# A change to a kernel

A Trainium2 kernel in Tile for eight cores. Each change is traced through the code before it is run; then its result is given, and at the end why.

## The inputs

From the reference program:

~~~python
D_MODEL = 1024
BATCH = 1
SEQ = 256
DEPTH = 2
D_POOL = D_MODEL // 2
POOL_WINDOWS = (2, 4, 8, 16)
N_POOL_GROUPS = len(POOL_WINDOWS)
POOL_GROUP = D_POOL // N_POOL_GROUPS
D_ATTN = D_MODEL // 2
HEAD_DIM = 64
N_HEADS = D_ATTN // HEAD_DIM
DILATED_PATTERNS = ((128, 1), (512, 4), (2048, 16))
Q_BLOCK = 128
D_IN = D_POOL + 3 * D_ATTN
D_FF = 2816
N_EXPERTS = 8
TOP_K = 2
D_FF_EXPERT = 3584
EPS = 1e-6
N_DENSE = (DEPTH + 1) // 2
N_MOE = DEPTH // 2
kernel_name = "hybrid_pool_dilated_attn_moe_block"
_drawn_inputs = setup_float32
def setup_float32(seed: int = 0) -> dict:
    key = jax.random.key(0)
    ks = jax.random.split(key, 20)
    f32 = jnp.float32
    nrm = lambda k, shape, fan_in: jax.random.normal(k, shape, f32) * (fan_in ** -0.5)
    gain = lambda k, shape: 1.0 + 0.05 * jax.random.normal(k, shape, f32)
    return {
        "x": jax.random.normal(ks[0], (BATCH, SEQ, D_MODEL), f32),
        "norm_mix": gain(ks[1], (DEPTH, D_MODEL)),
        "w_in": nrm(ks[2], (DEPTH, D_MODEL, D_IN), D_MODEL),
        "w_pool": nrm(ks[3], (DEPTH, N_POOL_GROUPS, POOL_GROUP, POOL_GROUP), POOL_GROUP),
        "pool_scale": gain(ks[4], (DEPTH, D_POOL)),
        "attn_gain": gain(ks[5], (DEPTH, D_ATTN)),
        "w_out": nrm(ks[6], (DEPTH, D_MODEL, D_MODEL), D_MODEL),
        "norm_ffn": gain(ks[7], (DEPTH, D_MODEL)),
        "ffn_wg": nrm(ks[8], (N_DENSE, D_MODEL, D_FF), D_MODEL),
        "ffn_wu": nrm(ks[9], (N_DENSE, D_MODEL, D_FF), D_MODEL),
        "ffn_wd": nrm(ks[10], (N_DENSE, D_FF, D_MODEL), D_FF),
        "w_router": nrm(ks[11], (N_MOE, D_MODEL, N_EXPERTS), D_MODEL),
        "moe_wg": nrm(ks[12], (N_MOE, N_EXPERTS, D_MODEL, D_FF_EXPERT), D_MODEL),
        "moe_wu": nrm(ks[13], (N_MOE, N_EXPERTS, D_MODEL, D_FF_EXPERT), D_MODEL),
        "moe_wd": nrm(ks[14], (N_MOE, N_EXPERTS, D_FF_EXPERT, D_MODEL), D_FF_EXPERT),
        "final_norm": gain(ks[15], (D_MODEL,)),
    }
def setup_float32(seed=0):
    import zlib
    import numpy as np
    out = dict(_drawn_inputs(seed))
    spreads = {}
    factors = {}
    for name, (base, spread) in spreads.items():
        noise = np.random.default_rng([zlib.crc32(name.encode()), seed]).standard_normal(out[name].shape)
        drawn = base * np.exp(spread * noise) if base else spread * noise
        out[name] = __import__('jax').numpy.asarray(drawn.astype(out[name].dtype))
    for name, factor in factors.items():
        out[name] = (out[name] * factor).astype(out[name].dtype)
    return out
def setup_inputs():
    return {k: jnp.asarray(v).astype(jnp.bfloat16) for k, v in setup_float32(0).items()}
~~~

## The kernel

This version passes the check below. Lines that stand in the diff are not repeated here, as marked.

~~~python
import contextlib
import numpy as np
from concourse import mybir
import concourse.bass as bass
F32 = mybir.dt.float32
I32 = mybir.dt.int32
BF = mybir.dt.bfloat16
ACT = mybir.ActivationFunctionType
ALU = mybir.AluOpType
AX = mybir.AxisListType
# ... lines 11 to 16 stand in the diff
        "norm_ffn": (None, ALL),
        "ffn_wg": (None, None, ALL),
        "ffn_wu": (None, None, ALL),
        "ffn_wd": (None, ALL, None),
        "w_router": (None, ALL, None),
        "moe_wg": (None, ALL, None, None),
        "moe_wu": (None, ALL, None, None),
        "moe_wd": (None, ALL, None, None),
        "final_norm": (ALL,),
    }
def _mask_const():
    q = np.arange(256)[:, None]
    k = np.arange(256)[None, :]
    d = q - k
    c = np.zeros((256, 256))
    for window, dil in ((128, 1), (512, 4), (2048, 16)):
        c += (d >= 0) & (d % dil == 0) & (d // dil <= window // dil)
    m = np.where(c > 0, np.log(np.maximum(c, 1)), -1e30).astype(np.float32)
    return np.ascontiguousarray(m.reshape(2, 128, 256).transpose(1, 0, 2))
def _band_const():
    t = np.arange(256)
    out = np.zeros((8, 256, 256))
    for core in range(8):
        w = (2, 4, 8, 16)[core // 2]
        lo = np.maximum(t + 1 - w, 0)
        cnt = t + 1 - lo
        src = np.arange(256)[:, None]
        out[core] = ((src >= lo[None]) & (src <= t[None])) / cnt[None]
        out[core] -= np.eye(256)
    return np.ascontiguousarray(out.reshape(8, 2, 128, 256).transpose(0, 2, 1, 3)).astype(mybir.dt.np(BF))
def kernel(tc, ins, outs):
    nc = tc.nc
    out = outs[0]
    V, S, T, P = nc.vector, nc.scalar, nc.tensor, nc.gpsimd
    pid = nc.partition_id()
    npb = mybir.dt.np(BF)
    ident_d = nc.inline_tensor(np.eye(128).astype(npb), name="ident_c")
    mask_d = nc.inline_tensor(_mask_const(), name="mask_c")
    band_d = nc.inline_tensor(_band_const(), name="band_c")
    tri_d = nc.inline_tensor(np.triu(np.ones((128, 128)), 1).astype(npb), name="tri_c")
    iota_d = nc.inline_tensor((np.arange(256) - 1000).astype(np.float32), name="iota_c")
# ... lines 58 to 69 stand in the diff
                kw["tag"] = tag
            if bufs:
                kw["bufs"] = bufs
            return (p or main).tile(shape, dt, name=name, **kw)
# ... lines 74 to 113 stand in the diff
        for h in range(4):
            ld(out=fgu[:, 2 * h:2 * h + 2, 0], in_=ins["ffn_wg"][0, 256 * h:256 * h + 256].rearrange("(k p) f -> p k f", p=128))
            ld(out=fgu[:, 2 * h:2 * h + 2, 1], in_=ins["ffn_wu"][0, 256 * h:256 * h + 256].rearrange("(k p) f -> p k f", p=128))
        for h in range(2):
            ld(out=fwd[:, h], in_=ins["ffn_wd"][0, 128 * h:128 * h + 128])
        ld(out=fwd[0:96, 2], in_=ins["ffn_wd"][0, 256:352])
        load_win(1)
        load_mix(1)
        wr = sb([128, 8], BF, "wr")
        ld(out=wr[:], in_=ins["w_router"][0])
        gR = sb([128, 128], BF, "gR")
        ld(out=gR[:], in_=ins["norm_ffn"][1].partition_broadcast(128))
        fnR = sb([128, 128], BF, "fnR")
# ... lines 127 to 132 stand in the diff
        wgs, wus = [], []
        for g in range(NG):
            pair = []
            for nm in ("moe_wg", "moe_wu"):
# ... lines 137 to 153 stand in the diff
        onesb = sb([128, 128], BF, "onesb")
# ... lines 155 to 161 stand in the diff
            ssas[nm] = sb([128, 9, c], F32, f"ssa{nm}")
            P.memset(ssas[nm][:, 8:9], EPS)
        def rstd(ssa, c, nm):
            t = sb([128, c], F32, f"rt{nm}", tag="rt", bufs=2)
            V.tensor_reduce(t[:], ssa[:].rearrange("p r c -> p c r"), AX.X, ALU.add)
            rc = sb([128, c], F32, f"rc{nm}", tag="rc", bufs=3)
            P.tensor_tensor(rc[:], t[:], mhalf[:, 0:c], ALU.pow)
# ... lines 169 to 189 stand in the diff
                i2 = cc.remote_dma_broadcast_einops(hT[:], msg[:], remote_sem=cc.sems[1], repeat="R p f -> S p R f")
                cc.wait_inc(cc.sems[0], i1, acquire=[ssa[:, 0:8]])
                cc.wait_inc(cc.sems[1], i2, acquire=[hT[:]])
            return hT, rstd(ssa, 2, nm)
# ... lines 194 to 218 stand in the diff
                T.matmul(p_[:], qT[:, i], kT[:, 0:128 * (i + 1)], start=True, stop=True)
                psc.append(p_)
            pd = ps([128, 256], F32, "pd")
# ... lines 222 to 257 stand in the diff
            T.matmul(po[:, 128:256], vo[:, 0], pT[:, 1], start=True, stop=False)
            T.matmul(po[:, 128:256], vo[:, 1], pT[:, 2], start=False, stop=True)
            V.tensor_scalar(yT[64:128], po[64:128], gyf[64:128, l:l + 1], None, ALU.mult)
            S.activation(sq[64:128], po[64:128], ACT.Square)
# ... lines 262 to 270 stand in the diff
                i2 = cc.remote_dma_broadcast_einops(ssa[:, 0:8], ss[:], remote_sem=cc.sems[1], repeat="R p f -> S p R f")
# ... lines 272 to 278 stand in the diff
                sl = slice(64 * h, 64 * h + 64)
                for j in range(2):
                    for k in range(8):
                        T.matmul(p_[:, j], yA[sl, k, 128 * j:128 * j + 128], wout[l][sl, k], start=(k == 0), stop=(k == 7))
# ... lines 283 to 289 stand in the diff
            rec = sb([128, 8, 2, 128], BF, f"rs{nm}", tag="rs")
            with tc.collective(replica_groups=GROUPS, shared_outs=[rec[:]], sems=1) as cc:
                i1 = cc.remote_dma_broadcast_einops(
# ... lines 293 to 303 stand in the diff
            rh = sb([128, 2], F32, "rh", ep)
            V.tensor_scalar(rh[:], rc[:], 0.5, None, ALU.mult)
            rq = sb([128, 2], F32, "rq", ep)
            V.tensor_tensor(rq[:], rc[:], rh[:], ALU.mult)
            h = sb([128, 2, 352], BF, "hf", ep)
            hfT = sb([128, 3, 2, 128], BF, "hfT", ep)
            ysend = sb([128, 8, 2, 128], BF, "ysf", tag="ysend")
            pgu = []
            for j in range(2):
                pg = ps([128, 352], F32, "pg")
                pu = ps([128, 352], F32, "pu")
                for q, p_ in ((0, pg), (1, pu)):
                    for k in range(8):
                        T.matmul(p_[:], hT[:, k, 128 * j:128 * j + 128], fgu[:, k, q], start=(k == 0), stop=(k == 7))
# ... lines 318 to 324 stand in the diff
                pt = ps([128, 3, 128], BF, "pt")
                for f in range(3):
                    m = (128, 128, 96)[f]
                    T.transpose(pt[0:m, f], h[:, j, 128 * f:128 * f + m], ident[:])
                S.copy(hfT[:, 0:2, j], pt[:, 0:2])
                V.tensor_copy(hfT[0:96, 2, j], pt[0:96, 2])
                for q in range(2):
                    py = ps([128, 512], F32, "py")
                    for f in range(3):
                        m = (128, 128, 96)[f]
                        T.matmul(py[:], hfT[0:m, f, j], fwd[0:m, f, 512 * q:512 * q + 512], start=(f == 0), stop=(f == 2))
                    dst = ysend[:, 4 * q:4 * q + 4, j]
                    src = py[:].rearrange("p (s d) -> p s d", s=4)
                    if q:
                        V.tensor_copy(dst, src)
# ... lines 340 to 371 stand in the diff
            T.matmul(plp[:, j], mT[:, j], wr[:], start=True, stop=True)
        V.tensor_copy(pl[:, :, 0:8], plp[:])
        X = sb([128, 8, 2, 128], BF, "X", tag="rs")
        pla = sb([128, 8, 18], F32, "pla")
        with tc.collective(replica_groups=GROUPS, shared_outs=[X[:], pla[:]], sems=2) as cc:
            i1 = cc.remote_dma_broadcast_einops(X[:].rearrange("p r j d -> p r (j d)"), msg[:].rearrange("p j d -> p (j d)"), remote_sem=cc.sems[0], repeat="R p f -> S p R f")
            i2 = cc.remote_dma_broadcast_einops(pla[:], pl[:].rearrange("p j c -> p (j c)"), remote_sem=cc.sems[1], repeat="R p f -> S p R f")
            cc.wait_inc(cc.sems[0], i1, acquire=[X[:]])
            cc.wait_inc(cc.sems[1], i2, acquire=[pla[:]])
        lg = sb([128, 2, 9], F32, "lg")
        V.tensor_reduce(lg[:].rearrange("p j c -> p (j c)"), pla[:].rearrange("p r c -> p c r"), AX.X, ALU.add)
        me = sb([128, 2], F32, "me")
        V.tensor_scalar(me[:], lg[:, :, 8], EPS, None, ALU.add)
        rc = sb([128, 2], F32, "rce")
        P.tensor_tensor(rc[:], me[:], mhalf[:, 0:2], ALU.pow)
        top = sb([128, 2, 8], F32, "top")
        mk = sb([128, 2, 8], F32, "mk")
# ... lines 389 to 395 stand in the diff
        for j in range(2):
            T.matmul(pcn[:], onesb[:], mo[:, j:j + 1], start=(j == 0), stop=(j == 1))
        prk = ps([128, 2], F32, "prk")
        T.matmul(prk[:, 0:1], tri[:], mo[:, 0:1], start=True, stop=True)
        T.matmul(prk[:, 1:2], tri[:], mo[:, 1:2], start=True, stop=False)
        T.matmul(prk[:, 1:2], onesb[:], mo[:, 0:1], start=False, stop=True)
        cnt = sb([1, 2], I32, "cnt")
        V.tensor_scalar(cnt[:, 0:1], pcn[0:1], 1.0, 128.0, ALU.max, ALU.min)
# ... lines 404 to 475 stand in the diff
        for j in range(2):
            V.tensor_tensor(msg[:, j], x4[:, j], fnR[:], ALU.mult)
        A = sb([128, 8, 2, 128], BF, "A", tag="rs")
        ssa = ssas["o"]
        with tc.collective(replica_groups=GROUPS, shared_outs=[A[:], ssa[:, 0:8]], sems=2) as cc:
            i2 = cc.remote_dma_broadcast_einops(ssa[:, 0:8], ss[:], remote_sem=cc.sems[1], repeat="R p f -> S p R f")
            i1 = cc.remote_dma_broadcast_einops(A[:].rearrange("p r j d -> p r (j d)"), msg[:].rearrange("p j d -> p (j d)"), remote_sem=cc.sems[0], repeat="R p f -> S p R f")
            cc.wait_inc(cc.sems[1], i2, acquire=[ssa[:, 0:8]])
            cc.wait_inc(cc.sems[0], i1, acquire=[A[:]])
# ... lines 485 to 490 stand in the diff
~~~

## The check

Each version is built for the chip and then run in the instruction-level simulator with its race detector on. The run must end, and the outputs must be finite and agree with the reference within bounds. A version can fail by a data race, a semaphore race, a deadlock, NaN or inf, wrong values, a read of memory that it has not written, or a refusal by the build. The simulator fills memory that was never written with NaN and refuses most reads of bytes that still belong to an earlier tile. Tile gives a tile its slot at its first write; tiles of one tag take their slots in the order in which the code first writes them, while other ready work may be reordered; a deadlock over slots is found when the kernel is built.

## Change 1, to the kernel above

~~~diff
--- before.py
+++ after.py
@@ -11,6 +11,7 @@
 ALL = ("core_a", "core_b", "hbm")
 GROUPS = [list(range(8))]
 EPS = 1e-6
+NF = 14
 def input_shard_spec():
     return {
         "w_out": (None, None, ALL),
@@ -58,12 +59,19 @@
     st = contextlib.ExitStack()
     with st:
         main = st.enter_context(tc.sbuf_pool(name="main", bufs=1))
-        psum = st.enter_context(tc.psum_pool(name="ps", bufs=8))
+        psf = st.enter_context(tc.psum_pool(name="psf", bufs=1))
         wst = st.enter_context(tc.sbuf_pool(name="wst", bufs=1))
+        wp = st.enter_context(tc.sbuf_pool(name="work", bufs=1))
         early = st.enter_context(contextlib.ExitStack())
         ep = early.enter_context(tc.sbuf_pool(name="early", bufs=1))
+        pse = st.enter_context(contextlib.ExitStack())
+        cur = [pse.enter_context(tc.psum_pool(name="ps", bufs=7))]
+        junk = psf.tile([128, 512], F32, name="junk")
+        def fill(rhs, n):
+            for _ in range(n):
+                T.matmul(junk[:, 0:rhs.shape[-1]], ident[:], rhs, start=True, stop=True)
         def ps(shape, dt=F32, name="ps"):
-            return psum.tile(shape, dt, name=name, tag="ps")
+            return cur[0].tile(shape, dt, name=name, tag="ps")
         def sb(shape, dt, name, p=None, tag=None, bufs=None):
             kw = {}
             if tag:
@@ -74,40 +82,42 @@
         ld, ld2 = nc.sync.dma_start, nc.scalar.dma_start
         xo = sb([128, 2, 128], BF, "xo", ep)
         ld(out=xo[:], in_=ins["x"][0, :, bass.ds(pid * 128, 128)].rearrange("(j p) d -> p j d", p=128))
+        pv = V.partition_id()
         ident = sb([128, 128], BF, "ident")
         ld2(out=ident[:], in_=ident_d[:])
-        gm = sb([128, 2], BF, "gm", ep)
-        gf = sb([128, 1], BF, "gf", ep)
-        gy = sb([128, 2], BF, "gy", ep)
+        gm = sb([128, 2], BF, "gm", wp)
+        gf = sb([128, 1], BF, "gf", wp)
+        gy = sb([128, 2], BF, "gy", wp)
         with nc.allow_non_contiguous_dma(reason="gain columns"):
-            for l in range(2):
-                ld2(out=gm[:, l:l + 1], in_=ins["norm_mix"][l, bass.ds(pid * 128, 128)].rearrange("(p o) -> p o", o=1))
-            ld2(out=gf[:], in_=ins["norm_ffn"][0].rearrange("(p o) -> p o", o=1))
-            for l in range(2):
-                ld2(out=gy[0:64, l:l + 1], in_=ins["pool_scale"][l, bass.ds(pid * 64, 64)].rearrange("(p o) -> p o", o=1))
-                ld2(out=gy[64:128, l:l + 1], in_=ins["attn_gain"][l, bass.ds(pid * 64, 64)].rearrange("(p o) -> p o", o=1))
+            ld2(out=gm[:], in_=ins["norm_mix"][:, bass.ds(pid * 128, 128)].rearrange("l p -> p l"))
+        def load_gains():
+            with nc.allow_non_contiguous_dma(reason="gain columns"):
+                ld(out=gy[0:64], in_=ins["pool_scale"][:, bass.ds(pid * 64, 64)].rearrange("l p -> p l"))
+                ld(out=gy[64:128], in_=ins["attn_gain"][:, bass.ds(pid * 64, 64)].rearrange("l p -> p l"))
+                ld(out=gf[:], in_=ins["norm_ffn"][0].rearrange("(p o) -> p o", o=1))
         win, wpool, wout = [], [], []
         def load_win(l):
-            w = sb([128, 8, 320], BF, f"win{l}", ep)
+            w = sb([128, 8, 320], BF, f"win{l}", (ep, wp)[l], f"win{l}")
             wi = ins["w_in"][l].rearrange("(k p) c -> p k c", p=128)
             for i in range(3):
                 ld(out=w[:, :, 64 * i:64 * i + 64], in_=wi[:, :, bass.ds(pid * 64 + (512 + 512 * i), 64)])
             ld(out=w[:, :, 192:320], in_=wi[:, :, bass.ds((pid // 2) * 128, 128)])
             win.append(w)
         def load_mix(l):
-            wp = sb([128, 64], BF, f"wpool{l}", ep)
-            ld(out=wp[:], in_=ins["w_pool"][l].rearrange("g c e -> c g e")[:, bass.ds(pid // 2, 1), bass.ds((pid % 2) * 64, 64)].rearrange("c g e -> c (g e)"))
-            wpool.append(wp)
-            w = sb([128, 8, 128], BF, f"wout{l}", ep)
+            wpl = sb([128, 64], BF, f"wpool{l}", wp)
+            ld(out=wpl[:], in_=ins["w_pool"][l].rearrange("g c e -> c g e")[:, bass.ds(pid // 2, 1), bass.ds((pid % 2) * 64, 64)].rearrange("c g e -> c (g e)"))
+            wpool.append(wpl)
+            w = sb([128, 8, 128], BF, f"wout{l}", (ep, wp)[l], f"wout{l}")
             wo = ins["w_out"][l]
             ld(out=w[0:64], in_=wo[0:512].rearrange("(r p) c -> p r c", p=64))
             ld(out=w[64:128], in_=wo[512:1024].rearrange("(r p) c -> p r c", p=64))
             wout.append(w)
-        band = sb([128, 2, 256], BF, "band", ep)
-        mask = sb([128, 2, 256], F32, "mask", ep)
+        band = sb([128, 2, 256], BF, "band", wp, "band")
+        mask = sb([128, 2, 256], F32, "mask", wp, "mask")
         load_win(0)
         ld(out=band[:], in_=band_d[bass.ds(pid, 1)].rearrange("o p j t -> (o p) j t"))
         ld(out=mask[:], in_=mask_d[:])
+        load_gains()
         load_mix(0)
         fgu = sb([128, 8, 2, 352], BF, "fgu", ep)
         fwd = sb([128, 3, 1024], BF, "fwd", ep)
@@ -127,6 +137,8 @@
         ld(out=fnR[:], in_=ins["final_norm"][:].partition_broadcast(128))
         tri = sb([128, 128], BF, "tri")
         ld(out=tri[:], in_=tri_d[:])
+        iota2 = sb([128, 512], BF, "iota2", wp, tag="te")
+        V.memset(iota2[:], 0.0)
         iota = sb([128, 256], F32, "iota")
         ld(out=iota[:], in_=iota_d[:].partition_broadcast(128))
         NG, FG = 7, 512
@@ -137,17 +149,28 @@
                 w = wst.tile([128, 8, FG], BF, name=f"{nm}{g}")
                 src = ins[nm][0, 0, :, FG * g:FG * g + FG].rearrange("(k p) f -> p k f", p=128)
                 k0 = 0
-                for kn in (1, 2, 1, 2, 2):
+                for kn in ((1, 1, 2, 1, 1, 2), (1, 1, 1, 2, 1, 1, 1))[g % 2]:
                     ld(out=w[:, k0:k0 + kn], in_=src[:, k0:k0 + kn])
                     k0 += kn
                 pair.append(w)
             wgs.append(pair[0])
             wus.append(pair[1])
-        gmf = sb([128, 2], F32, "gmf", ep)
-        gff = sb([128, 1], F32, "gff", ep)
-        gyf = sb([128, 2], F32, "gyf", ep)
+        wds = []
+        def load_wd(q, gs, p, tag=None, bufs=None):
+            row = wds[q] if len(wds) > q else []
+            for g in gs:
+                w = sb([128, 4, 512], BF, f"wd{q}{g}", p, tag, bufs)
+                for h in range(2):
+                    ld(out=w[:, 2 * h:2 * h + 2], in_=ins["moe_wd"][0, 0, 512 * g + 256 * h:512 * g + 256 * h + 256, 512 * q:512 * q + 512].rearrange("(k p) d -> p k d", p=128))
+                row.append(w)
+            if len(wds) == q:
+                wds.append(row)
+        load_wd(0, range(4), wst)
+        gmf = sb([128, 2], F32, "gmf", wp)
+        gff = sb([128, 1], F32, "gff", wp)
+        gyf = sb([128, 2], F32, "gyf", wp)
         V.tensor_copy(gmf[:], gm[:])
-        bones = sb([128, 2], BF, "bones", ep)
+        bones = sb([128, 2], BF, "bones", wp)
         V.memset(bones[:], 0.0)
         V.memset(bones[0:64, 0:1], 1.0)
         V.memset(bones[64:128, 1:2], 1.0)
@@ -155,7 +178,7 @@
         V.memset(onesb[:], 1.0)
         mhalf = sb([128, 4], F32, "mhalf")
         P.memset(mhalf[:], -0.5)
-        vo = sb([128, 2, 128], BF, "vo", ep)
+        vo = sb([128, 2, 128], BF, "vo", wp)
         P.memset(vo[:], 1.0)
         ssas = {}
         for nm, c in (("m0", 2), ("y0", 4), ("f", 2), ("m1", 2), ("y1", 4), ("o", 2)):
@@ -169,21 +192,23 @@
             return rc
         def sumsq(x, nm):
             ss = sb([128, 2], F32, f"ss{nm}", tag="ss", bufs=2)
-            jk = sb([128, 128], BF, f"jk{nm}", tag="jk", bufs=2)
+            jk = sb([128, 128], BF, f"jk{nm}", tag="jk")
             for j in range(2):
                 S.activation(jk[:], x[:, j], ACT.Square, scale=1.0 / 32, accum_out=ss[:, j:j + 1])
             return ss
         def norm_gather(x, xb, gcol, nm):
+            ss = sumsq(xb or x, nm)
             if xb is None:
                 xb = sb([128, 2, 128], BF, f"xb{nm}", tag="xb", bufs=2)
-                V.tensor_copy(xb[:], x[:])
+                for j in range(2):
+                    V.tensor_copy(xb[:, j], x[:, j])
             tp = ps([128, 2, 128], BF, "tp")
             for j in range(2):
                 T.transpose(tp[:, j], xb[:, j], ident[:])
-            ss = sumsq(x, nm)
-            msg = sb([128, 256], BF, f"msg{nm}", tag="msg", bufs=2)
+            msg = sb([128, 256], BF, f"msg{nm}", tag="msg")
             V.tensor_scalar(msg[:], tp[:].rearrange("p j t -> p (j t)"), gcol, None, ALU.mult)
-            hT = sb([128, 8, 256], BF, f"hT{nm}", ep, tag="hT", bufs=2)
+            fill(msg[:], NF)
+            hT = sb([128, 8, 256], BF, f"hT{nm}", wp, tag="hT", bufs=2)
             ssa = ssas[nm]
             with tc.collective(replica_groups=GROUPS, shared_outs=[hT[:], ssa[:, 0:8]], sems=2) as cc:
                 i1 = cc.remote_dma_broadcast_einops(ssa[:, 0:8], ss[:], remote_sem=cc.sems[0], repeat="R p f -> S p R f")
@@ -194,25 +219,29 @@
         def mixer(l, x, xb):
             hT, rc = norm_gather(x, xb, gmf[:, l:l + 1], f"m{l}")
             W = win[l]
-            pj = [ps([128, 320], F32, "pj") for _ in range(2)]
+            pqk = ps([128, 2, 128], F32, "pqk")
+            pvu = [ps([128, 192], F32, "pvu") for _ in range(2)]
+            qk = sb([128, 2, 128], BF, f"qk{l}", wp, tag="qk")
+            u = sb([128, 2, 128], BF, f"u{l}", wp, tag="u")
             for j in range(2):
                 for k in range(8):
-                    T.matmul(pj[j][:], hT[:, k, 128 * j:128 * j + 128], W[:, k], start=(k == 0), stop=(k == 7))
-            qk = sb([128, 2, 128], BF, f"qk{l}", ep, tag="qk")
-            V.tensor_scalar(qk[:, 0], pj[0][:, 0:128], rc[:, 0:1], None, ALU.mult)
-            S.activation(qk[:, 1], pj[1][:, 0:128], ACT.Copy, scale=rc[:, 1:2])
-            u = sb([128, 2, 128], BF, f"u{l}", ep, tag="u")
-            for j in range(2):
-                S.activation(u[:, j], pj[j][:, 192:320], ACT.Copy, scale=rc[:, j:j + 1])
+                    T.matmul(pqk[:, j], hT[:, k, 128 * j:128 * j + 128], W[:, k, 0:128], start=(k == 0), stop=(k == 7))
+            V.tensor_scalar(qk[:, 0], pqk[:, 0], rc[:, 0:1], None, ALU.mult)
+            S.activation(qk[:, 1], pqk[:, 1], ACT.Copy, scale=rc[:, 1:2])
             ptq = ps([128, 2, 128], BF, "ptq")
             for j in range(2):
-                T.transpose(ptq[:, j], qk[:, j], ident[:])
-            qT = sb([64, 2, 128], BF, f"qT{l}", ep, tag="qT")
-            kT = sb([64, 256], BF, f"kT{l}", ep, tag="kT")
+                for k in range(8):
+                    T.matmul(pvu[j][:], hT[:, k, 128 * j:128 * j + 128], W[:, k, 128:320], start=(k == 0), stop=(k == 7))
+                if j == 0:
+                    for jj in range(2):
+                        T.transpose(ptq[:, jj], qk[:, jj], ident[:])
+            qT = sb([64, 2, 128], BF, f"qT{l}", wp, tag="qT")
+            kT = sb([64, 256], BF, f"kT{l}", wp, tag="kT")
             V.tensor_scalar(qT[:], ptq[0:64], 0.125, None, ALU.mult)
             V.tensor_copy(kT[:], ptq[64:128].rearrange("p j t -> p (j t)"))
             for j in range(2):
-                S.activation(vo[:, j, 64:128], pj[j][:, 128:192], ACT.Copy, scale=rc[:, j:j + 1])
+                S.activation(u[:, j], pvu[j][:, 64:192], ACT.Copy, scale=rc[:, j:j + 1])
+                S.activation(vo[:, j, 64:128], pvu[j][:, 0:64], ACT.Copy, scale=rc[:, j:j + 1])
             psc = []
             for i in range(2):
                 p_ = ps([128, 128 * (i + 1)], F32, "psc")
@@ -222,36 +251,36 @@
             T.matmul(pd[:, 0:128], u[:, 0], band[:, 0, 0:128], start=True, stop=True)
             T.matmul(pd[:, 128:256], u[:, 0], band[:, 0, 128:256], start=True, stop=False)
             T.matmul(pd[:, 128:256], u[:, 1], band[:, 1, 128:256], start=False, stop=True)
-            dT = sb([128, 256], BF, f"dT{l}", ep, tag="dT")
+            dT = sb([128, 256], BF, f"dT{l}", wp, tag="dT")
             S.copy(dT[:], pd[:])
             pz = ps([64, 256], F32, "pz")
             T.matmul(pz[:], wpool[l][:], dT[:], start=True, stop=True)
             pes, nms, dens = [], [], []
             for i in range(2):
                 kk = 128 * (i + 1)
-                s = sb([128, kk], F32, f"s{l}{i}", ep, tag=f"s{i}")
+                s = sb([128, kk], F32, f"s{l}{i}", wp, tag=f"s{i}")
                 V.tensor_tensor(s[:], psc[i][:], mask[:, i, 0:kk], ALU.add)
-                nm = sb([128, 1], F32, f"nm{l}{i}", ep, tag=f"nm{i}")
+                nm = sb([128, 1], F32, f"nm{l}{i}", wp, tag=f"nm{i}")
                 V.tensor_reduce(nm[:], s[:], AX.X, ALU.max, negate=True)
-                pe = sb([128, kk], BF, f"pe{l}{i}", ep, tag=f"pe{i}")
-                den = sb([128, 1], F32, f"den{l}{i}", ep, tag=f"den{i}")
+                pe = sb([128, kk], BF, f"pe{l}{i}", wp, tag=f"pe{i}")
+                den = sb([128, 1], F32, f"den{l}{i}", wp, tag=f"den{i}")
                 S.activation(pe[:], s[:], ACT.Exp, bias=nm[:], accum_out=den[:])
                 pes.append(pe)
                 dens.append(den)
             ptp = ps([128, 3, 128], BF, "ptp")
-            pT = sb([128, 3, 128], BF, f"pT{l}", ep, tag="pT")
+            pT = sb([128, 3, 128], BF, f"pT{l}", wp, tag="pT")
             po = ps([128, 256], F32, "po")
             n = 0
             for i in range(2):
-                rd = sb([128, 1], F32, f"rd{l}{i}", ep, tag=f"rd{i}")
+                rd = sb([128, 1], F32, f"rd{l}{i}", wp, tag=f"rd{i}")
                 V.reciprocal(rd[:], dens[i][:])
                 V.tensor_scalar(pes[i][:], pes[i][:], rd[:], None, ALU.mult)
                 for j in range(i + 1):
                     T.transpose(ptp[:, n + j], pes[i][:, 128 * j:128 * j + 128], ident[:])
                 V.tensor_copy(pT[:, n:n + i + 1], ptp[:, n:n + i + 1])
                 n += i + 1
-            sq = sb([128, 256], BF, f"sqy{l}", ep, tag="sq")
-            yT = sb([128, 256], BF, f"yT{l}", ep, tag="yT")
+            sq = sb([128, 256], BF, f"sqy{l}", wp, tag="sq")
+            yT = sb([128, 256], BF, f"yT{l}", wp, tag="yT")
             S.activation(yT[0:64], pz[:], ACT.Copy, scale=gyf[0:64, l:l + 1])
             S.activation(sq[0:64], pz[:], ACT.Square)
             T.matmul(po[:, 0:128], vo[:, 0], pT[:, 0], start=True, stop=True)
@@ -262,9 +291,10 @@
             pss = ps([128, 2, 2], F32, "pssy")
             for j in range(2):
                 T.matmul(pss[:, j], sq[:, 128 * j:128 * j + 128], bones[:], start=True, stop=True)
+            fill(yT[:], NF)
             ss = sb([128, 4], F32, f"ssy{l}", tag="ssy")
             V.tensor_scalar(ss[:], pss[:].rearrange("p j h -> p (j h)"), 1.0 / 512, None, ALU.mult)
-            yA = sb([128, 8, 256], BF, f"yA{l}", ep, tag="hT", bufs=2)
+            yA = sb([128, 8, 256], BF, f"yA{l}", wp, tag="hT", bufs=2)
             ssa = ssas[f"y{l}"]
             with tc.collective(replica_groups=GROUPS, shared_outs=[yA[:], ssa[:, 0:8]], sems=2) as cc:
                 i1 = cc.remote_dma_broadcast_einops(yA[:], yT[:], remote_sem=cc.sems[0], repeat="R p f -> S p R f")
@@ -272,7 +302,7 @@
                 cc.wait_inc(cc.sems[0], i1, acquire=[yA[:]])
                 cc.wait_inc(cc.sems[1], i2, acquire=[ssa[:, 0:8]])
             rzo = rstd(ssa, 4, f"y{l}")
-            xn = sb([128, 2, 128], F32, f"xn{l}", tag="xn", bufs=3)
+            xn = sb([128, 2, 128], F32, f"xn{l}", tag="xn", bufs=2)
             pzo = []
             for h in range(2):
                 p_ = ps([128, 2, 128], F32, "pzo")
@@ -283,7 +313,6 @@
                 pzo.append(p_)
             for j in range(2):
                 V.scalar_tensor_tensor(xn[:, j], pzo[0][:, j], rzo[:, 2 * j:2 * j + 1], x[:, j], ALU.mult, ALU.add)
-            for j in range(2):
                 V.scalar_tensor_tensor(xn[:, j], pzo[1][:, j], rzo[:, 2 * j + 1:2 * j + 2], xn[:, j], ALU.mult, ALU.add)
             return xn
         def alltoall_sum(ysend, x, nm):
@@ -293,11 +322,13 @@
                     rec[:].rearrange("p r j d -> p r (j d)"), ysend[:].rearrange("p r j d -> p r (j d)"),
                     remote_sem=cc.sems[0], rearrange="R p S f -> S p R f")
                 cc.wait_inc(cc.sems[0], i1, acquire=[rec[:]])
+            fill(ysend[:, 7].rearrange("p j d -> p (j d)"), NF)
             pr = ps([128, 2, 128], F32, "pr")
             for k in range(8):
                 T.matmul(pr[:].rearrange("p j d -> p (j d)"), ident[:], rec[:, k].rearrange("p j d -> p (j d)"), start=(k == 0), stop=(k == 7))
-            xn = sb([128, 2, 128], F32, f"xs{nm}", tag="xn", bufs=3)
-            V.tensor_tensor(xn[:], x[:], pr[:], ALU.add)
+            xn = sb([128, 2, 128], F32, f"xs{nm}", tag="xn", bufs=2)
+            for j in range(2):
+                V.tensor_tensor(xn[:, j], x[:, j], pr[:, j], ALU.add)
             return xn
         def ffn(x):
             hT, rc = norm_gather(x, None, gff[:], "f")
@@ -318,7 +349,7 @@
                 pgu.append((pg, pu))
             for j in range(2):
                 pg, pu = pgu[j]
-                t = sb([128, 352], F32, f"t{j}", ep, tag="tf", bufs=2)
+                t = sb([128, 352], F32, f"t{j}", wp, tag="te")
                 S.activation(t[:], pg[:], ACT.Tanh, scale=rh[:, j:j + 1])
                 V.scalar_tensor_tensor(t[:], t[:], 1.0, pg[:], ALU.add, ALU.mult)
                 V.scalar_tensor_tensor(h[:, j], t[:], rq[:, j:j + 1], pu[:], ALU.mult, ALU.mult)
@@ -340,32 +371,30 @@
                     else:
                         S.copy(dst, src)
             return alltoall_sum(ysend, x, "f")
-        x0 = sb([128, 2, 128], F32, "x0", tag="xn", bufs=3)
+        x0 = sb([128, 2, 128], F32, "x0", tag="xn", bufs=2)
         V.tensor_copy(x0[:], xo[:])
         V.tensor_copy(gyf[:], gy[:])
         V.tensor_copy(gff[:], gf[:])
         x1 = mixer(0, x0, xo)
         x2 = ffn(x1)
+        early.close()
+        lp = st.enter_context(tc.sbuf_pool(name="late", bufs=1, reuse_waits="tile"))
+        load_wd(0, (4, 5, 6), lp)
+        load_wd(1, range(4), lp)
         x3 = mixer(1, x2, None)
-        early.close()
-        lp = st.enter_context(tc.sbuf_pool(name="late", bufs=1))
-        wds = []
-        for f in range(28):
-            if f % 4 == 0:
-                w = lp.tile([128, 4, 1024], BF, name=f"wd{f}")
-                wds.append(w)
-            ld(out=w[:, f % 4], in_=ins["moe_wd"][0, 0, 128 * f:128 * f + 128])
+        load_wd(1, (4, 5), wp, "hT", 2)
+        load_wd(1, (6,), wp, "win1")
         msg = sb([128, 2, 128], BF, "msge", tag="xb", bufs=2)
         for j in range(2):
             V.tensor_tensor(msg[:, j], x3[:, j], gR[:], ALU.mult)
         pl = sb([128, 2, 9], F32, "pl")
-        jk = sb([128, 128], BF, "jke", tag="jk", bufs=2)
+        jk = sb([128, 128], BF, "jke", tag="jk")
         for j in range(2):
             S.activation(jk[:], x3[:, j], ACT.Square, scale=1.0 / 32, accum_out=pl[:, j, 8:9])
         tp = ps([128, 2, 128], BF, "tp")
         for j in range(2):
             T.transpose(tp[:, j], msg[:, j], ident[:])
-        mT = sb([128, 2, 128], BF, "mT", tag="msg", bufs=2)
+        mT = sb([128, 2, 128], BF, "mT", tag="msg")
         V.tensor_copy(mT[:], tp[:])
         plp = ps([128, 2, 8], F32, "plp")
         for j in range(2):
@@ -389,7 +418,6 @@
         for j in range(2):
             V.max(top[:, j], lg[:, j, 0:8])
             V.tensor_scalar(mk[:, j], lg[:, j, 0:8], top[:, j, 1:2], None, ALU.is_ge)
-        pv = V.partition_id()
         mo = sb([128, 2], BF, "mo")
         V.tensor_copy(mo[:], mk[:, :, bass.ds(pv, 1)].rearrange("p j o -> p (j o)"))
         pcn = ps([128, 1], F32, "pcn")
@@ -404,72 +432,99 @@
         V.tensor_copy(cnt[:, 1:2], pcn[0:1])
         rk = sb([128, 2], F32, "rk")
         V.scalar_tensor_tensor(rk[:], mo[:], -1000.0, prk[:], ALU.mult, ALU.add)
-        PO = sb([128, 2, 128], BF, "PO")
-        for j in range(2):
-            V.tensor_scalar(PO[:, j], iota[:, 0:128], rk[:, j:j + 1], rc[:, j:j + 1], ALU.is_equal, ALU.mult)
-        xs = sb([128, 8, 128], BF, "xs")
-        for q in range(2):
-            pxs = ps([128, 4, 128], F32, "pxs")
-            for dd in range(4):
-                for j in range(2):
-                    T.matmul(pxs[:, dd], X[:, 4 * q + dd, j], PO[:, j], start=(j == 0), stop=(j == 1))
-            if q:
-                S.copy(xs[:, 4:8], pxs[:])
-            else:
-                V.tensor_copy(xs[:, 0:4], pxs[:])
-        ln = sb([128, 2], F32, "ln")
-        V.scalar_tensor_tensor(ln[:], top[:, :, 0], -1.0, rc[:], ALU.mult, ALU.mult)
-        ex = sb([128, 2, 8], F32, "ex")
-        for j in range(2):
-            S.activation(ex[:, j], lg[:, j, 0:8], ACT.Exp, scale=rc[:, j:j + 1], bias=ln[:, j:j + 1])
-        V.tensor_tensor(ex[:], ex[:], mk[:], ALU.mult)
-        dn = sb([128, 2], F32, "dn")
-        V.tensor_reduce(dn[:], ex[:], AX.X, ALU.add)
-        V.reciprocal(dn[:], dn[:])
-        go = sb([128, 2], F32, "go")
-        V.scalar_tensor_tensor(go[:], ex[:, :, bass.ds(pv, 1)].rearrange("p j o -> p (j o)"), 0.5, dn[:], ALU.mult, ALU.mult)
-        GO = sb([128, 2, 128], BF, "GO")
-        for j in range(2):
-            V.tensor_scalar(GO[:, j], iota[:, 0:128], rk[:, j:j + 1], go[:, j:j + 1], ALU.is_equal, ALU.mult)
-        ptg = ps([128, 2, 128], BF, "ptg")
-        for j in range(2):
-            T.transpose(ptg[:, j], GO[:, j], ident[:])
-        GT = sb([128, 2, 128], BF, "GT")
-        S.copy(GT[:], ptg[:])
         n = T.value_load(cnt[0:1, 0:1], min_val=1, max_val=128)
         sr = T.shape_register(0)
         T.move_shape([sr], [[(1, n)]])
-        h = sb([128, 28, 128], BF, "h", lp)
-        for g in range(NG):
-            pgu = [ps([128, 4, 128], F32, "pge") for _ in range(2)]
-            for q, W in ((0, wgs[g]), (1, wus[g])):
-                for f in range(4):
-                    for k in range(8):
-                        wt = W[:, k, 128 * f:128 * f + 128]
-                        if k == 0:
-                            T.matmul(pgu[q][:, f], wt, xs[:, k], start=True, stop=False)
+        pse.close()
+        pg_pool = st.enter_context(tc.psum_pool(name="pgp", bufs=1, reuse_waits="tile"))
+        pgt = [[pg_pool.tile([128, 4, 128], F32, name=f"pg{b}{q}") for q in range(2)] for b in range(2)]
+        cur[0] = st.enter_context(tc.psum_pool(name="psl", bufs=3, reuse_waits="tile"))
+        for b in range(2):
+            for q in range(2):
+                (V.memset(pgt[b][q][:], 0.0) if q else S.activation(pgt[b][q][:].rearrange("p f s -> p (f s)"), iota2[:], ACT.Copy, scale=0.0))
+        ysend = sb([128, 8, 2, 128], BF, "yse", tag="ysend")
+        def moe_chunk(c):
+            def dyn(ap):
+                return ap if c else ap.shape_from_register(sr)
+            io = iota[:, 128 * c:128 * c + 128]
+            PO = sb([128, 2, 128], BF, f"PO{c}", wp, tag="qk")
+            for j in range(2):
+                V.tensor_scalar(PO[:, j], io, rk[:, j:j + 1], rc[:, j:j + 1], ALU.is_equal, ALU.mult)
+            xs = sb([128, 8, 128], BF, f"xse{c}", wp, tag="mask")
+            for q in range(2):
+                pxs = ps([128, 4, 128], F32, "pxs")
+                for dd in range(4):
+                    for j in range(2):
+                        T.matmul(pxs[:, dd], X[:, 4 * q + dd, j], PO[:, j], start=(j == 0), stop=(j == 1))
+                if q:
+                    S.copy(xs[:, 4:8], pxs[:])
+                else:
+                    V.tensor_copy(xs[:, 0:4], pxs[:])
+            if c == 0:
+                ln = sb([128, 2], F32, "ln")
+                V.scalar_tensor_tensor(ln[:], top[:, :, 0], -1.0, rc[:], ALU.mult, ALU.mult)
+                ex = sb([128, 2, 8], F32, "ex")
+                for j in range(2):
+                    S.activation(ex[:, j], lg[:, j, 0:8], ACT.Exp, scale=rc[:, j:j + 1], bias=ln[:, j:j + 1])
+                V.tensor_tensor(ex[:], ex[:], mk[:], ALU.mult)
+                dn = sb([128, 2], F32, "dn")
+                V.tensor_reduce(dn[:], ex[:], AX.X, ALU.add)
+                V.reciprocal(dn[:], dn[:])
+                V.scalar_tensor_tensor(go[:], ex[:, :, bass.ds(pv, 1)].rearrange("p j o -> p (j o)"), 0.5, dn[:], ALU.mult, ALU.mult)
+            GO = sb([128, 2, 128], BF, f"GO{c}", wp, tag="u")
+            for j in range(2):
+                V.tensor_scalar(GO[:, j], io, rk[:, j:j + 1], go[:, j:j + 1], ALU.is_equal, ALU.mult)
+            ptg = ps([128, 2, 128], BF, "ptg")
+            for j in range(2):
+                T.transpose(ptg[:, j], GO[:, j], ident[:])
+            GT = sb([128, 2, 128], BF, f"GT{c}", wp, tag="GT")
+            S.copy(GT[:], ptg[:])
+            hs = []
+            for g in range(NG):
+                pgu = pgt[g % 2]
+                for q, W in ((0, wgs[g]), (1, wus[g])):
+                    for f in range(4):
+                        for k in range(8):
+                            T.matmul(dyn(pgu[q][:, f]), W[:, k, 128 * f:128 * f + 128], dyn(xs[:, k]), start=(k == 0), stop=(k == 7))
+                t = sb([128, 4, 128], F32, f"te{g}", wp, tag="te")
+                S.activation(t[:], pgu[0][:], ACT.Tanh, scale=0.5)
+                V.scalar_tensor_tensor(t[:], t[:], 1.0, pgu[0][:], ALU.add, ALU.mult)
+                h = sb([128, 4, 128], BF, f"he{c}{g}", wp, tag=("band", "s1", "he2", "he3", "he4", "he5", "he6")[g])
+                V.tensor_tensor(h[:], t[:], pgu[1][:], ALU.mult)
+                hs.append(h)
+            yT2 = sb([128, 2, 4, 128], BF, f"yT2{c}", wp, tag="wout1")
+            for q in range(2):
+                pdn = ps([128, 4, 128], F32, "pdn")
+                for d in range(4):
+                    for f in range(28):
+                        wt = wds[q][f // 4][:, f % 4, 128 * d:128 * d + 128]
+                        if f == 0:
+                            T.matmul(pdn[:, d], wt, hs[0][:, 0], start=True, stop=False)
                         else:
-                            T.matmul(pgu[q][:, f].shape_from_register(sr), wt, xs[:, k].shape_from_register(sr), start=False, stop=(k == 7))
-            t = sb([128, 4, 128], F32, f"te{g}", lp, tag="te", bufs=2)
-            S.activation(t[:], pgu[0][:], ACT.Tanh, scale=0.5)
-            V.scalar_tensor_tensor(t[:], t[:], 1.0, pgu[0][:], ALU.add, ALU.mult)
-            V.tensor_tensor(h[:, 4 * g:4 * g + 4], t[:], pgu[1][:], ALU.mult)
-        pys = [ps([128, 512], F32, "pys") for _ in range(2)]
-        for f in range(28):
-            for q in range(2):
-                T.matmul(pys[q][:], h[:, f], wds[f // 4][:, f % 4, 512 * q:512 * q + 512], start=(f == 0), stop=(f == 27))
-        ys = sb([128, 1024], BF, "ys", lp)
-        S.copy(ys[:, 0:512], pys[0][:])
-        V.tensor_copy(ys[:, 512:1024], pys[1][:])
-        ysend = sb([128, 8, 2, 128], BF, "yse", tag="ysend")
-        for j in range(2):
-            for q in range(2):
-                pc = ps([128, 4, 128], F32, "pc")
-                T.matmul(pc[:].rearrange("p s d -> p (s d)"), GT[:, j], ys[:, 512 * q:512 * q + 512], start=True, stop=True)
-                if q:
-                    V.tensor_copy(ysend[:, 4:8, j], pc[:])
-                else:
-                    S.copy(ysend[:, 0:4, j], pc[:])
+                            T.matmul(dyn(pdn[:, d]), wt, dyn(hs[f // 4][:, f % 4]), start=False, stop=(f == 27))
+                S.copy(yT2[:, q, 0:2], pdn[:, 0:2])
+                V.tensor_copy(yT2[:, q, 2:4], pdn[:, 2:4])
+                pys = ps([128, 4, 128], BF, "pys")
+                for d in range(4):
+                    T.transpose(pys[:, d], yT2[:, q, d], ident[:])
+                ys = sb([128, 4, 128], BF, f"ys{c}{q}", wp, tag="ys", bufs=2)
+                S.copy(ys[:, 0:2], pys[:, 0:2])
+                V.tensor_copy(ys[:, 2:4], pys[:, 2:4])
+                for j in range(2):
+                    pc = ps([128, 4, 128], F32, "pc")
+                    T.matmul(pc[:].rearrange("p s d -> p (s d)"), GT[:, j], ys[:].rearrange("p s d -> p (s d)"), start=True, stop=True)
+                    dst = ysend[:, 4 * q:4 * q + 4, j]
+                    if c:
+                        V.tensor_tensor(dst, dst, pc[:], ALU.add)
+                    elif j:
+                        V.tensor_copy(dst, pc[:])
+                    else:
+                        S.copy(dst, pc[:])
+        go = sb([128, 2], F32, "go")
+        moe_chunk(0)
+        total = nc.values_load(cnt[0:1, 1:2], min_val=0, max_val=256)
+        with tc.If(total > 128):
+            moe_chunk(1)
         x4 = alltoall_sum(ysend, x3, "e")
         ss = sumsq(x4, "o")
         msg = sb([128, 2, 128], BF, "msgo", tag="xb", bufs=2)
@@ -485,6 +540,7 @@
         rc = rstd(ssa, 2, "o")
         res = sb([128, 2, 8, 128], BF, "res", tag="ysend")
         V.tensor_scalar(res[:, 0], A[:, :, 0], rc[:, 0:1], None, ALU.mult)
-        S.activation(res[:, 1], A[:, :, 1], ACT.Copy, scale=rc[:, 1:2])
+        S.activation(res[:, 1, 4:8], A[:, 4:8, 1], ACT.Copy, scale=rc[:, 1:2])
+        V.tensor_scalar(res[:, 1, 0:4], A[:, 0:4, 1], rc[:, 1:2], None, ALU.mult)
         for j in range(2):
             (nc.sync, nc.scalar)[j].dma_start(out=out[0, 128 * j:128 * j + 128, :], in_=res[:, j].rearrange("p k d -> p (k d)"))
~~~

### Trace

1. Hunks in order.
 - `NF = 14` is a fill count.
 - Pools: `psf` (1 bank) and `ps` with 7 bufs replace 8 bufs. A `wp` pool is added, and `fill` writes `junk`.
 - Gains are loaded by two-column DMAs; `win1`, `wout1`, `band` and `mask` get tags in `wp`.
 - `iota2`, [128,512] BF, takes tag `te` in `wp` and is memset to 0.
 - Expert weights load in new pieces; `load_wd` builds `wds[q][g]`.
 - `norm_gather` moves `sumsq` earlier; `jk` and `msg` drop to one buffer.
 - `mixer` splits `pj` into `pqk` and `pvu`; its tiles move to `wp`.
 - Residual adds are split per j; `xn` goes to 2 bufs.
 - The `ffn` scratch `t` takes tag `te` in `wp`, no bufs given.
 - `early` closes before `mixer(1)`; `late` opens there.
 - The PSUM pools are swapped, four `pgt` tiles are primed, and `moe_chunk` runs once, then under an `If`.
 - The final scaling is split across two engines.

2. PSUM count. First phase: `junk` 1 + `ps` 7 = 8 banks. Second phase: `junk` 1 + `pgt` 2×2 = 4 + `psl` 3 = 8. A tile [128,4,128] F32 is 2048 bytes, one bank. The 8 banks suffice in both phases. The four `pgt` banks must lie among the seven old `ps` banks, because `junk` stays live in its own pool.

3. `fill`: `T.matmul(junk[:, 0:rhs.shape[-1]], ident[:], rhs, start=True, stop=True)`. The rhs widths are 256, so the output fits one bank. Nobody reads `junk`. All writers are TensorE, and the Trainium skill's PSUM page states that matmuls start and complete in program order. Harmless.

4. `load_wd` bookkeeping. Call (0, range(4)): `wds` is empty, so `row = []`, then appended, giving g 0..3. Call (0, (4,5,6)): `len(wds)` is 1 > 0, so the row is extended to 7 entries. Call (1, range(4)): 1 > 1 is false, so a new row is appended. The last two calls extend it to g 4, 5, 6. Use is `wds[q][f // 4][:, f % 4, ...]`: f=0 gives g 0, k 0; f=13 gives g 3, k 1; f=27 gives g 6, k 3. The DMA row is 512g + 256h + 128k', so f=27 reads rows 3456..3583, which matches. The weight pieces sum 1+1+2+1+1+2 = 8 and 1+1+1+2+1+1+1 = 8.

5. Tag `hT`, two slots of 4096 bytes. Order: `hTm0`, `yA0`, `hTf`, `hTm1`, `yA1`, then `wd14`, `wd15`. `wd14` needs `hTm1` released, `wd15` needs `yA1` released; both have their last readers in `mixer(1)`, written before. `wd16` (4096 bytes) follows `win1` (5120 bytes), last read in `mixer(1)`. Each waits only backwards.

6. SBUF space in bytes, padded to 32. `wst`: 14×8192 + 4×4096 = 131072. The larger of `early` (about 28096) and `late` (7×4096 = 28672) is 28672. `wp`: about 36000, with `te` at 2048, `hT` 8192, `he2`..`he6` 5120, `ys` 2048. `main`: about 16576, counting `rs` 4096 and `ysend` 4096. The sum is about 212320, against about 208 KiB. It fits narrowly on the printed sizes.

7. Tag `te`, one slot (pool `bufs=1`, no override). Its tiles, in written order:
 - `iota2 = sb([128, 512], BF, "iota2", wp, tag="te")`, first written by `V.memset(iota2[:], 0.0)`;
 - `t = sb([128, 352], F32, f"t{j}", wp, tag="te")`, first written in `ffn` by `S.activation(t[:], pg[:], ACT.Tanh, ...)`, for j = 0 and 1;
 - `t = sb([128, 4, 128], F32, f"te{g}", wp, tag="te")` in `moe_chunk`, g 0..6.
 Question: is `iota2` finished with before `t0` needs the slot? Its only printed reader is `S.activation(pgt[b][q][:].rearrange("p f s -> p (f s)"), iota2[:], ACT.Copy, scale=0.0)`, for q=0, b=0 and 1. That stands after `pse.close()`, far below `x2 = ffn(x1)`. A tile's release depends on all its accessors, so `t0` must wait for both of those activations.

8. Can those activations be reordered ahead of `ffn`? They write `pgt[0][0]` and `pgt[1][0]`, placed over banks of the closed `ps` pool, and `reuse_waits="tile"` makes them wait for the old tiles in those banks. With seven slots, the ps tiles after `ffn` starts (`pg`, `pu` twice, `pt`, `py`, then `pr`, `tp`, `pqk`, `pvu` and onwards to `pcn`, `prk`) go round the banks several times. Every bank therefore has late tenants fed by `x2`, `x3` and the router result. The value chain is `t0` -> `h` -> `ysend` -> `alltoall_sum` -> `x2` -> `mixer(1)` -> `lg` -> `pcn`. Even the four banks of `pg`/`pu` are freed only after the tanh into `t`. So the activations cannot go first.

9. The cycle: `t0`'s first write waits for the `te` slot held by `iota2`; `iota2` is released only after the priming activations; these wait for PSUM banks whose tenants need `t0`. Nothing else frees the slot, since the tag has one buffer. Could it be a stale read instead? That would need `t0` to take the slot while `iota2` still has a reader outstanding, which the release rule excludes. The cycle lies in slot allocation, found while building.

10. Remaining places. `te{g}` after the priming waits only backwards. `ysend` is fully written by chunk 0: q selects sends 0..3 or 4..7, j 0 and 1; chunk 1 adds to it. `pgt` columns beyond n hold finite primed values, and `xs`, `PO` and `GO` are full width. In `pdn` the f=0 matmul writes the full 128 columns, so later narrower ones leave nothing unwritten. `mask`, `band`, `s1`, `qk`, `u` and `wout1` are retaken after `mixer(1)`'s last reads. `go` is allocated outside the `If` and first written in chunk 0. `V.memset` and ScalarE Copy into F32 PSUM are legal 4-byte writes. `mixer(1)`'s `xn` is the fifth `xn` tile; `x3` then holds a slot until `alltoall_sum`, with `x4` taking the other.

11. Forecast: the slot cycle on `te` holds on every schedule, at build time, ahead of any simulated access. The narrow space sum is the only rival, and it fits on the printed lines. A deadlock over slots is expected.

Verdict before the run: it deadlocks (chance of passing: 4 in 100).

### Result

The version deadlocked.

~~~text
concourse.bass_interp.DeadlockException: Deadlock detected!
Tile t0_611 (needed by I-612, InstActivation from kernel.py::353) is waiting for a slot of tag 'te' of pool 'work' (bufs=1); all of that tag's slots are held by iota2_178.
Tile wd16_918 (needed by I-919, InstDMACopy from kernel.py::164) is waiting for a slot of tag 'win1' of pool 'work' (bufs=1); all of that tag's slots are held by win1_160.
If the tiles on a line above must be live at the same time, raise bufs= for their tag or give some of them another tag.
Core 0, ins I-613, InstTensorScalarPtr from kernel.py::354 deadlocked waiting for instruction I-612, InstActivation from kernel.py::353 to complete in instruction I-613
Core 0, ins I-614, InstTensorScalarPtr from kernel.py::355 deadlocked waiting for instruction I-613, InstTensorScalarPtr from kernel.py::354 to complete in instruction I-614
Core 0, ins I-616, InstMatmult from kernel.py::359 deadlocked waiting for instruction I-614, InstTensorScalarPtr from kernel.py::355 to complete in instruction I-616
Core 0, ins I-617, InstMatmult from kernel.py::359 deadlocked waiting for instruction I-614, InstTensorScalarPtr from kernel.py::355 to complete in instruction I-617
Core 0, ins I-617, InstMatmult from kernel.py::359 deadlocked waiting for instruction I-616, InstMatmult from kernel.py::359 to start in instruction I-617
Core 0, ins I-618, InstMatmult from kernel.py::359 deadlocked waiting for instruction I-616, InstMatmult from kernel.py::359 to start in instruction I-618
Core 0, ins I-619, InstTensorCopy from kernel.py::360 deadlocked waiting for instruction I-617, InstMatmult from kernel.py::359 to complete in instruction I-619
Core 0, ins I-619, InstTensorCopy from kernel.py::360 deadlocked waiting for instru
~~~

## Trying a fix

Steps 7 to 9 found this: `t0_611` (I-612) waits for tag `te`, held by `iota2_178`; `wd16_918` behind `win1_160` is its consequence, as `win1` awaits `mixer(1)`. The repair must order `iota2` after `t1`; moving its allocation and memset to the priming does so within the same slot.

~~~diff
--- before.py
+++ after.py
@@ -138,6 +138,4 @@
         tri = sb([128, 128], BF, "tri")
         ld(out=tri[:], in_=tri_d[:])
-        iota2 = sb([128, 512], BF, "iota2", wp, tag="te")
-        V.memset(iota2[:], 0.0)
         iota = sb([128, 256], F32, "iota")
         ld(out=iota[:], in_=iota_d[:].partition_broadcast(128))
@@ -440,4 +438,6 @@
         pgt = [[pg_pool.tile([128, 4, 128], F32, name=f"pg{b}{q}") for q in range(2)] for b in range(2)]
         cur[0] = st.enter_context(tc.psum_pool(name="psl", bufs=3, reuse_waits="tile"))
+        iota2 = sb([128, 512], BF, "iota2", wp, tag="te")
+        V.memset(iota2[:], 0.0)
         for b in range(2):
             for q in range(2):
~~~

The `te` order becomes `t0`, `t1`, `iota2`, `te0` onwards, and each tile waits only for earlier readers. `win1` is then released after `mixer(1)`, so `wd16` can load. The slot stays 2048 bytes, so no space is added. The main risk is a fault hidden behind the deadlock, in the replaced PSUM pools, the register-shaped matmuls or the second chunk under `tc.If`; their printed lines look sound. Chance of passing: 82 in 100.

The patched version passed the check.

The run confirms that the new `te` order removes the slot deadlock and that nothing behind it fails the check; it was not run on a chip. The patch cures the fault and keeps the priming split. It gives up only the early memset. "must order `iota2` after `t1`" is too strong: priming the q=0 banks with `V.memset`, as q=1 already does, would need no `iota2` at all.

## Why change 1 failed

The rule comes from Tile: a tag's slot is freed only after all accessors of the tile in it, and tiles of one tag are first written in code order. With one buffer, a later tile waits for every reader of the earlier one, wherever that reader stands. Before the change there was no such tile, and `t` in `ffn` used `tag="tf", bufs=2`, so nothing outside `ffn` could hold its slot.

On a chip. The build stops while the instructions are being ordered, so no program exists and nothing reaches a chip.

The trace in hindsight. The forecast of a deadlock was right. Steps 7 to 9 decided it, and the patched version, which changes only where `iota2` is allocated and set, passed.

Step 1 is too broad where it says that gains "are loaded by two-column DMAs": `gm` and `gy` are, but `gf` still comes by a one-column load.

Step 10 is false where it says that `mixer(1)`'s `xn` "is the fifth `xn` tile". The order is `x0`, `xn0`, `xsf`, `xn1`, `xse`, so it is the fourth and `x4` is the fifth; two slots still suffice.

The passing run shows that the space suffices, since the patch leaves the `te` slot's size as it was. The `wd16` line does not refute step 5: that wait points backwards to `mixer(1)`, itself blocked.

To carry over. When a tile is given a tag shared with other tiles, list the tag's tiles in order of first write and check that each one's last access can run before the first write of the tile that needs its slot, which with one buffer is the next tile. Include accesses held back by something else, such as a later PSUM pool.
